# Two-layer modulated transformer trunk with convolution, Fourier, attention and MLP blocks

A Trainium2 kernel in Tile, and a series of changes to it. Each change is traced through the code, then its result is given.

The kernel keeps the residual stream feature-major in SBUF, in three token chunks (512, 512 and 256), and runs two modulated layers over it. The fp32 operands of the large products are split into a high and a low part, and `mm3` adds three products of them in PSUM; the class `Seven` runs the large MLPs as seven block products per unit, with PE order fixed by `in_order`. Norm squares, weight splits and the modulation products run on ACT, DVE and POOL beside the matmuls, many of them called from the `beside`, `todo`, `later` and `fillers` lists. Buffers come from tagged pools with few slots ("ny" has 3, "ps" 8, "wsp" 4, "wraw" 3), and Tile orders reads and writes of each tile. Queries, keys and values go through DRAM to the attention of the second layer, after which a second MLP writes `out`.

## The inputs

The reference program's inputs, by name, type and shape:

~~~text
x: float32 [1, 1024, 1024]
c: float32 [1, 1024]
ctx: float32 [1, 256, 1024]
c_ctx: float32 [1024]
ada_w: float32 [2, 1024, 6144]
ada_b: float32 [2, 6144]
norm_mix_g: float32 [2, 1024]
norm_mlp_g: float32 [2, 1024]
mlp_w1: float32 [2, 1024, 4096]
mlp_w2: float32 [2, 4096, 1024]
ab_w_in: float32 [1, 1024, 2048]
ab_conv_w: float32 [1, 3, 512]
ab_w_out: float32 [1, 1024, 1024]
na_w_qkv: float32 [1, 1024, 3072]
na_q_g: float32 [1, 64]
na_k_g: float32 [1, 64]
na_rpb: float32 [1, 16, 15, 31]
na_w_out: float32 [1, 1024, 1024]
~~~

## The kernel

This version passes the check below. Parts that the changes do not touch are left out, as marked.

~~~python
from contextlib import ExitStack, contextmanager, nullcontext
import concourse.bass as bass
import concourse.tile as tile
from concourse import mybir
from concourse.masks import make_identity
from concourse._compat import with_exitstack
F32 = mybir.dt.float32
F32R = mybir.dt.float32r
BF16 = mybir.dt.bfloat16
AF = mybir.ActivationFunctionType
ALU = mybir.AluOpType
AX = mybir.AxisListType
PSUM = bass.MemoryType.PSUM
DRAM = bass.MemoryType.DRAM
P = 128
D = 1024
DT = 8
NLAT = 1024
NCTX = 256
NTOK = NLAT + NCTX
EPS = 1e-6
CHUNKS = [(0, 512, 0), (512, 512, 0), (1024, 256, 1)]
BIG = -1.0e38
def rev(ap2d, hi, lo):
    if lo == 0:
        return ap2d[:, hi::-1]
    return ap2d[:, hi:lo - 1:-1]
@with_exitstack
def trunk(ctx: ExitStack, tc, x_t, cx_t, vecs, cc, ada, ada_t, w_in, w_out_2, w_fold, w_32, mlp_w1, mlp_w2, w_qkv, na_w_out_2, na_w_out_4, bias_pad,
          dft_lat, dft_ctx, dft_ch, att_mask, out):
    nc = tc.nc
    PE, ACT, DVE, POOL, SP = nc.tensor, nc.scalar, nc.vector, nc.gpsimd, nc.sync
    pp = ctx.enter_context(tc.tile_pool(name="pp", bufs=1))
    wp = ctx.enter_context(tc.tile_pool(name="wp", bufs=4))
    psp = ctx.enter_context(tc.tile_pool(name="psp", bufs=8, space=PSUM))
    dr = ctx.enter_context(tc.tile_pool(name="dr", bufs=1, space=DRAM))
    latest = {}
    @contextmanager
    def in_order(*only):
        traced = nc.cur_bb.bb.instructions
        start = len(traced)
        yield
        for i in traced[start:]:
            if only and i.engine not in only:
                continue
            if i.engine in latest:
                tc.add_manual_dep(i, latest[i.engine], mybir.DependencyInfo(mybir.DependencyClass.NoSync, mybir.DependencyReason.DATA),
                                  reason="in_order")
            latest[i.engine] = i.name
    def bank():
        return psp.tile([P, 512], F32, tag="ps", name="ps")
    waiting = []
    fillers = []
    def after(n, fn):
        waiting.append([n, fn])
    def tick(fill=0):
        for w in waiting:
            w[0] -= 1
        while waiting and min(w[0] for w in waiting) <= 0:
            k = min(range(len(waiting)), key=lambda a: waiting[a][0])
            waiting.pop(k)[1]()
        for _ in range(fill):
            if fillers:
                fillers.pop(0)()
    def flush():
        while waiting or fillers:
            tick(1)
    ident = pp.tile([P, P], F32, name="ident")
    make_identity(nc, ident)
    ones = pp.tile([P, P], F32, name="ones")
    POOL.memset(ones, 1.0)
    def warm(n):
        ps = bank()
        for _ in range(n):
            PE.matmul(ps[:, 0:P], lhsT=ones, rhs=ident, start=True, stop=True)
    def transpose(dst, src, rows=P):
        PE.transpose(dst, src, ident[:rows, :rows])
    vec = pp.tile([P, 160], F32, name="vec")
    SP.dma_start(vec, vecs)
    def ada_bias(l):
        return vec[:, 48 * l:48 * l + 48]
    def gain(which, l):
        return vec[:, 96 + 16 * which + 8 * l:96 + 16 * which + 8 * l + 8]
    def conv_tap(w, j):
        return vec[:, 144 + 4 * w + j:144 + 4 * w + j + 1]
    mods = [pp.tile([P, 48, 2], F32, name=f"mods{l}") for l in range(2)]
    gtile = [[pp.tile([P, DT, 2], F32, name=f"g{l}{k}") for k in range(2)] for l in range(2)]
    ctx5 = ExitStack()
    bp = ctx5.enter_context(tc.tile_pool(name="bigp", bufs=1))
    x_ctx = lambda: bp.tile([P, DT, NCTX], F32, tag="xT2", name="xT2", bufs=1)
    x_all = [pp.tile([P, DT, w], F32, name=f"xT{i}") for i, (_, w, _) in enumerate(CHUNKS[0:2])] + [x_ctx()]
    xT = [[x_all[i][:, d, :] for i in range(3)] for d in range(DT)]
    slot, ntmp = [NTOK], [4]
    def big(name, dt=F32R):
        return bp.tile([P, slot[0]], dt, tag="big", name=name, bufs=24)
    def tmp(dt=F32):
        return bp.tile([P, 512], dt, tag="tmp", name="tmp", bufs=ntmp[0])
    def keep():
        return bp.tile([P, 512], F32, tag="ny", name="ny", bufs=3)
# ... lines 100 to 104 left out
    condT = bp.tile([P, DT, 32], F32, tag="ny", name="condT", bufs=3)
# ... lines 106 to 108 left out
    cond_d = dr.tile([2, D], F32, name="cond_d")
# ... lines 110 to 113 left out
    qk_gain = pp.tile([P, 2], F32, name="qk_gain")
# ... lines 115 to 117 left out
    def ada_issue():
        l, m, kq, dh = ada_next.pop(0)
        raw = wp.tile([P, D], F32, tag="wraw", name="raw", bufs=3)
        SP.dma_start(raw, ada_t[l, m, kq, dh])
        ada_raw.append((l, m, kq, dh, raw))
# ... lines 123 to 137 left out
        def copy():
            ACT.copy(sb, pa)
# ... lines 140 to 150 left out
    def make_gain(l, k, d0=0, d1=DT):
        DVE.scalar_tensor_tensor(
            out=gtile[l][k][:, d0:d1, :], in0=mods[l][:, 24 * k + 8 + d0:24 * k + 8 + d1, :], scalar=1.0,
            in1=gain(k, l)[:, d0:d1].unsqueeze(2).broadcast_to([P, d1 - d0, 2]), op0=ALU.add, op1=ALU.mult)
    junk = bp.tile([P, 256], BF16, name="junk")
    parts = bp.tile([P, 4, DT, 2], F32, name="parts")
    in_cond = {}
    def ada_cond(kq, s):
        if in_cond.get(s, (None,))[0] != kq:
            t = bp.tile([P, 256], F32, tag=f"cond{s}", name="cond_b", bufs=1)
# ... lines 161 to 163 left out
    ada_open = []
    def ada_op():
        if not ada_open:
            if not ada_raw:
                return
            ada_open.extend((ada_raw[0], s, d) for s in range(2) for d in range(4))
        (l, m, kq, dh, raw), s, d = ada_open.pop(0)
        cond_b = ada_cond(kq, s)
        DVE.tensor_tensor_reduce(out=junk, in0=raw[:, d * 256:d * 256 + 256], in1=cond_b, op0=ALU.mult,
                                 op1=ALU.add, scale=1.0, scalar=0.0, accum_out=parts[:, kq, 4 * dh + d, s:s + 1])
        if s == 1 and d == 3:
            ada_raw.pop(0)
        if d == 3:
            nxt = ada_raw[1:] if s == 0 else ada_raw
            if nxt:
                ada_cond(nxt[0][2], s)
            elif ada_next:
                ada_cond(ada_next[0][2], s)
        if (s, d) == (1, 3) and (kq, dh) == ada_last(m):
            mm = mods[l][:, 8 * m:8 * m + 8, :]
            DVE.tensor_tensor(out=parts[:, 0:2], in0=parts[:, 0:2], in1=parts[:, 2:4], op=ALU.add)
            DVE.tensor_tensor(out=mm, in0=parts[:, 0], in1=parts[:, 1], op=ALU.add)
            DVE.tensor_tensor(out=mm, in0=mm, in1=ada_bias(l)[:, 8 * m:8 * m + 8].unsqueeze(2).broadcast_to([P, DT, 2]), op=ALU.add)
            if m % 3 == 1:
                make_gain(l, m // 3)
    def ada_step():
        for _ in range(8):
            ada_op()
    def ada_order(m):
        return [(kq, dh) for kq in (range(4) if m % 2 == 0 else range(3, -1, -1)) for dh in range(2)]
    def ada_last(m):
        return ada_order(m)[-1]
    def ada_filler():
        if ada_raw:
            ada_step()
        if ada_next:
            ada_issue()
    def split_act(dst_hi, dst_lo, src, lo_eng):
        ACT.copy(dst_hi, src)
        lo_eng.tensor_tensor(out=dst_lo, in0=src, in1=dst_hi.bitcast(F32), op=ALU.subtract)
    def pieces(src, n, room=None):
        raw = wp.tile([P, D], F32, tag="wraw", bufs=3, name="raw")
        SP.dma_start(raw[:, 0:512 * n], src)
        ws = []
        for i in range(n):
            w = room() if room else wp.tile([P, 1024], F32R, tag="wsp", name="wsp")
# ... lines 210 to 212 left out
    def folded(src):
        raw = wp.tile([P, D], F32, tag="wraw", bufs=3, name="raw")
# ... lines 215 to 222 left out
    def plan_dense(w, ms):
        plan.append([(w[m], 2) for m in ms])
    def plan_partial(w):
        for m in range(w.shape[0]):
            plan.append([(w[m], 1)])
    def ahead(live):
        while plan and live + sum(len(u) for u in ready) + sum(n for _, n in plan[0]) <= 4:
            ready.append([w for a in plan.pop(0) for w in pieces(*a)])
    def take():
        if not ready:
            ready.append([w for a in plan.pop(0) for w in pieces(*a)])
        u = ready.pop(0)
        ahead(len(u))
        return u
    def mm3(ps, whi, wlo, ahi, alo, first, last):
        PE.matmul(ps, lhsT=whi, rhs=ahi, start=first, stop=False)
        PE.matmul(ps, lhsT=whi, rhs=alo, start=False, stop=False)
        PE.matmul(ps, lhsT=wlo, rhs=ahi, start=False, stop=last)
    def dense(pcs, ci, ahi, alo, ks=(0, DT), ps=None):
        off, w, _ = CHUNKS[ci]
        if ps is None:
            ps = bank()
        for kt in range(*ks):
            pc = pcs[kt // 4]
            q = kt % 4
            mm3(ps[:, :w], pc[:, q * P:q * P + P], pc[:, 512 + q * P:512 + q * P + P],
                ahi[kt][:, off:off + w], alo[kt][:, off:off + w], kt == 0, kt == DT - 1)
        return ps
    def residual(ps, dt, ci, l, k):
        s = CHUNKS[ci][2]
        DVE.scalar_tensor_tensor(out=xT[dt][ci], in0=ps, scalar=mods[l][:, 24 * k + 16 + dt, s:s + 1],
                                 in1=xT[dt][ci], op0=ALU.mult, op1=ALU.add)
    def partial_groups(ahi, alo, l, k, cis, kt, done=None, lag=0):
# ... lines 256 to 258 left out
        state = {}
        def run(m, ci, lo_k, hi_k):
            off, w, _ = CHUNKS[ci]
            if m % nm == 0 and ("m", m // nm) not in state:
                state["m", m // nm] = take()[0]
            pc = state["m", m // nm]
            if (m, ci) not in state:
                state[m, ci] = bank()
            ps = state[m, ci]
            for q in range(lo_k, hi_k):
                o = q * n + (m % nm) * P
                mm3(ps[:, :w], pc[:, o:o + P], pc[:, 512 + o:512 + o + P],
                    ahi[q][:, off:off + w], alo[q][:, off:off + w], q == 0, q == kt - 1)
            if hi_k == kt:
                residual(ps[:, :w], m, ci, l, k)
                if done:
                    done(m, ci)
# ... lines 276 to 285 left out
    def rsqrt_newton(v, y, t):
        return [lambda: ACT.activation(y, v, AF.Abs_reciprocal_sqrt),
                lambda: DVE.scalar_tensor_tensor(out=t, in0=y, scalar=-0.5, in1=y, op0=ALU.mult, op1=ALU.mult),
                lambda: DVE.tensor_tensor(out=t, in0=t, in1=v, op=ALU.mult),
                lambda: DVE.scalar_tensor_tensor(out=y, in0=t, scalar=1.5, in1=y, op0=ALU.add, op1=ALU.mult)]
    eps = pp.tile([P, 1], F32, name="eps")
    POOL.memset(eps, EPS)
    class Norm:
        def __init__(self, l, k, hi, lo, room=None, psum=()):
            self.l, self.k, self.hi, self.lo, self.psum = l, k, hi, lo, psum
            self.acc, self.y = {}, {}
            self.room = room or (lambda ci, which: keep())
        def square(self, dt, ci, eng=DVE):
            w = CHUNKS[ci][1]
            if dt == 0:
                self.acc[ci] = self.room(ci, 0)
                ACT.activation(self.acc[ci][:, :w], xT[dt][ci], AF.Square)
                return
            sq = tmp()
            ACT.activation(sq[:, :w], xT[dt][ci], AF.Square)
            eng.tensor_tensor(out=self.acc[ci][:, :w], in0=self.acc[ci][:, :w], in1=sq[:, :w], op=ALU.add)
        def stat(self, ci, ps=None):
            for step in self.stat_steps(ci, ps):
                step()
# ... lines 310 to 324 left out
        def out(self, dt, ci, on_dve=None):
            for step in self.out_steps(dt, ci, on_dve):
                step()
# ... lines 328 to 338 left out
            def high():
                ACT.activation(a, a, AF.Identity, bias=sh, scale=g)
                ACT.copy(hs, a)
            return (lambda: POOL.tensor_tensor(out=a, in0=x, in1=y, op=ALU.mult), high,
                    lambda: DVE.tensor_tensor(out=ls, in0=a, in1=hs.bitcast(F32), op=ALU.subtract))
        def all_out(self, ci):
            for dt in range(DT):
                self.out(dt, ci)
        def start(self, ci):
            self.stat(ci)
            self.all_out(ci)
# ... lines 350 to 359 left out
    def load_x(ci):
        off, w, s = CHUNKS[ci]
        src = (x_t[:, off:off + w] if s == 0 else cx_t).rearrange("(a p) t -> p a t", p=P)
        for q in range(0, DT, 4):
            SP.dma_start(x_all[ci][:, q:q + 4, :], src[:, q:q + 4, :])
# ... lines 365 to 370 left out
    def load_ada(q):
        cols[q] = ada_quarter(q)
    raw0 = []
    def load_w0(hf):
        for i in range(3 * hf, 3 * hf + 3):
            if i % 2 == 0:
                raw0.append(wp.tile([P, D], F32, tag="wraw", bufs=3, name="raw"))
# ... lines 378 to 398 left out
    def evac_c(j, ci, ps):
        off, w, _ = CHUNKS[ci]
        ax = axs[j]
        DVE.tensor_tensor(out=ax[:, off:off + w], in0=ps[:, :w], in1=ax[:, off:off + w], op=ALU.mult)
    def conv(j, cv=None, spans=((0, NLAT), (NLAT, NCTX))):
        ax, cv = axs[j], cv or big("cv", F32)
        for o, n in spans:
# ... lines 406 to 416 left out
    for j in range(4):
        if j == 0:
            open_ = {}
            w0 = []
            def part(ci, q, g):
                open_[ci, g] = dense(w0[g::3], ci, h_hi, h_lo, (2 * q, 2 * q + 2), open_.get((ci, g)))
                if q == 3 and g < 2:
                    (evac_x, evac_c)[g](0, ci, open_[ci, g])
            def square(ci, dt, eng=DVE):
                off, w, _ = CHUNKS[ci]
                acc = sq[dt % 2][:, off:off + w]
                if dt < 2:
                    ACT.activation(acc, xT[dt][ci], AF.Square)
                    return
                t = big("sq", F32)[:, 0:w]
                ACT.activation(t, xT[dt][ci], AF.Square)
                eng.tensor_tensor(out=acc, in0=acc, in1=t, op=ALU.add)
            def sums(ci):
                off, w, _ = CHUNKS[ci]
                ps = bank()
# ... lines 437 to 446 left out
            def products(q):
                for m in (1, 0):
                    cols[q][0](m)
                cols[q][1]()
            def finish(q):
                cols[q][2]()
            def piece(hf, g):
                i = 3 * hf + g
                w = wp.tile([P, 1024], F32R, tag="wsp", name="wsp") if i < 4 else big("w0")
# ... lines 456 to 589 left out
    tc_ = [bp.tile([P, 512], F32R, tag="ny", name="tc", bufs=3) for _ in range(2)]
# ... lines 591 to 670 left out
    def mixed(dst, src, col):
        hi = tmp(F32R)[r24, 0:src.shape[1]]
        ACT.copy(hi, src)
        DVE.scalar_tensor_tensor(out=dst, in0=hi.bitcast(F32), scalar=vec[r24, col:col + 1], in1=src, op0=ALU.mult, op1=ALU.add)
# ... lines 675 to 713 left out
    def row_32():
        raw = wp.tile([P, D], F32, tag="wraw", bufs=3, name="raw")
# ... lines 716 to 791 left out
    norm.out(7, 2)
    def close_stream(ga, gb, first, norm, wait=0):
        for g in ga:
            g()
        todo = []
        for ci in first:
            todo.append(lambda ci=ci: norm.stat(ci))
            todo.extend(lambda ci=ci, dt=dt: norm.out(dt, ci) for dt in range(DT))
        per = -(-len(todo) // max(1, len(gb) - 1 - wait))
        for i, g in enumerate(gb):
            g()
# ... lines 803 to 809 left out
    def ctx_raw():
        n = len(w_raw)
        if n < 64:
            fc, k = divmod(n, 8)
            w_raw.append(wp.tile([P, D], F32, tag="wraw", bufs=3, name="raw"))
# ... lines 815 to 818 left out
    def ctx_make(ahead_):
        while w_at[0] < 128 and len(w_made) < ahead_:
# ... lines 821 to 823 left out
            w = wp.tile([P, 1024], F32R, tag="wsp", name="wsp")
# ... lines 825 to 834 left out
    def ctx_w():
        ctx_make(4)
        return w_made.pop(0)
# ... lines 838 to 844 left out
    lower, upper = range(0, 4), range(4, 8)
    def whole(hl, eng, t):
        eng.tensor_tensor(out=t, in0=hl[0].bitcast(F32), in1=hl[1].bitcast(F32), op=ALU.add)
        return t
    def parts_of(dst, src, eng):
        for hi, lo, cs in (((dst[0], dst[1], H0),) if not isinstance(dst[0], tuple)
                           else zip(dst[0], dst[1], (slice(0, 256), slice(256, 512)))):
            split_act(hi, lo, src[:, cs], eng)
    def fresh(src):
        w = wp.tile([P, 1024], F32R, tag="wsp", name="wsp")
        split_act(w[:, H0], w[:, H1], src, POOL)
        return w
    def raw_w():
        return wp.tile([P, D], F32, tag="wraw", bufs=3, name="raw")
    def squared(r, uh, ul, src):
        ACT.activation(r, src, AF.Relu)
        ACT.activation(uh, r, AF.Square)
        POOL.tensor_tensor(out=r, in0=r, in1=r, op=ALU.mult)
        DVE.tensor_tensor(out=ul, in0=r, in1=uh.bitcast(F32), op=ALU.subtract)
    def added(ps, s):
        c = tmp()
        DVE.tensor_tensor(out=c, in0=ps, in1=s, op=ALU.add)
        return c
    class Seven:
        def __init__(self, l, hi, lo, units, room, first=(), twice=False):
            self.l, self.hi, self.lo, self.units, self.room = l, hi, lo, units, room
            self.t, self.raws, self.sums, self.made, self.makers, self.beside = {}, {}, {}, [], [], []
            add = self.makers.append
            for i in first:
                for j in range(4):
                    add(lambda i=i, j=j: self.make_down(i, j))
            for i in units:
                add(lambda i=i: fresh(self.raws[i, 0][:, H0]))
                if i > units[0]:
                    for j in range(4):
                        add(lambda i=i, j=j: self.make_down(i - 1, j))
                add(lambda i=i: self.make_s2(i))
                add(lambda i=i: fresh(self.raws[i, 0][:, H1]))
                add(lambda i=i: fresh(self.raws[i, 1][:, H0]))
                add(lambda i=i: self.make_s1(i))
                add(lambda i=i: self.make_a22(i))
                add(lambda i=i: self.make_s4(i))
            for j in (0, 1, 2, 3) * (2 if twice else 1):
                add(lambda j=j: self.make_down(units[-1], j))
        def up_raw(self, i, j):
            if i in self.units:
                self.raws[i, j] = raw_w()
                SP.dma_start(self.raws[i, j], mlp_w1[self.l][2 * i + j])
        def down_raw(self, i, j):
            r = self.raws["d", i, j] = raw_w()
            src = mlp_w2[self.l, i // 2, 4 * j:4 * j + 4, :, 256 * (i % 2):256 * (i % 2) + 256]
            SP.dma_start(r.rearrange("p (m c) -> p m c", m=4), src.rearrange("m p c -> p m c"))
# ... lines 897 to 916 left out
        def make_s1(self, i):
            self.up_raw(i + 1, 0)
            return fresh(self.sums.pop(i))
        def make_a22(self, i):
            w = fresh(self.raws.pop((i, 1))[:, H1])
            self.down_raw(i, 0)
            return w
        def make_s4(self, i):
            w = fresh(self.raws.pop((i, 0))[:, H0])
            self.down_raw(i, 1)
            return w
        def make(self, n):
            while self.makers and len(self.made) < n:
                self.made.append(self.makers.pop(0)())
        def next_w(self):
            self.make(4)
            return self.made.pop(0)
        def quarter(self, kts, cs):
            return [(self.hi[kt][:, cs], self.lo[kt][:, cs]) for kt in kts]
        def product(self, ps, bs, first):
            w = self.next_w()
            for kt, (bh, bl) in enumerate(bs):
                wh, wl = w[:, kt * P:kt * P + P], w[:, 512 + kt * P:512 + kt * P + P]
                for n, (a, b) in enumerate(((wh, bh), (wh, bl), (wl, bh))):
                    for p, cs in ((b, H0),) if not isinstance(b, tuple) else zip(b, (slice(0, 256), slice(256, 512))):
                        PE.matmul(ps[:, cs], lhsT=a, rhs=p, start=(first and kt == 0 and n == 0), stop=(kt == 3 and n == 2),
                                  skip_group_check=True)
        def head(self, i):
            a = bank()
            self.product(a, self.quarter(lower, H0), True)
            s1 = keep()
            ACT.copy(s1, a)
            return a, s1
        def tail(self, i, head, beside=()):
            a, s1 = head
            beside = list(beside)
            step = lambda: beside.pop(0)() if beside else None
            us = self.room(i)
            b, c, u2, u3 = bank(), bank(), keep(), keep()
            part = lambda n, cs: (us[n][0][:, cs], us[n][1][:, cs])
            self.product(b, self.t["t2"], True)
            step()
            DVE.tensor_tensor(out=u2, in0=b, in1=s1, op=ALU.add)
            self.product(a, self.quarter(upper, H0), False)
            step()
            squared(tmp(), *part(0, H0), a)
            self.product(b, self.quarter(lower, H1), False)
            step()
            DVE.tensor_tensor(out=u3, in0=b, in1=s1, op=ALU.add)
            self.product(c, self.t["t1"], True)
            step()
            c22 = added(c, u3)
            squared(c22, *part(1, H1), c22)
            self.product(b, self.t["t4"], False)
            step()
            c21 = added(b, s1)
            squared(c21, *part(1, H0), c21)
            self.product(c, self.quarter(upper, H1), False)
            c12 = added(c, u2)
            squared(c12, *part(0, H1), c12)
            return us
        def group(self, us, w, m, ci):
            cs = (H0, H1)[ci]
            ps = bank()
            for kt in range(2):
                o = 256 * (m % 2) + P * kt
                mm3(ps, w[:, o:o + P], w[:, 512 + o:512 + o + P], us[kt][0][:, cs], us[kt][1][:, cs], kt == 0, kt == 1)
            residual(ps, m, ci, self.l, 1)
        def down(self, us, done=None, beside=()):
            beside = list(beside)
            for j in range(0, 4, 2):
                w = [self.next_w(), self.next_w()]
                for ci in range(2):
                    for q in range(4):
                        self.group(us, w[q // 2], 2 * j + q, ci)
                        if done:
                            done(2 * j + q, ci)
                        if beside and q % 2:
                            beside.pop(0)()
        def down_by_chunk(self, us, done, beside):
            beside = list(beside)
            for ci in range(2):
                for m in range(DT):
                    if m % 2 == 0:
                        w = self.next_w()
                    self.group(us, w, m, ci)
                    done(m, ci)
                    for f in beside.pop(0) if beside else ():
                        f()
        def run(self, last):
            with in_order(mybir.EngineType.PE):
                head = self.head(self.units[0])
                for i in self.units:
                    us = self.tail(i, head, self.beside if i + 1 not in self.units else ())
                    if i + 1 in self.units:
                        head = self.head(i + 1)
                        self.between(i, us)
                    else:
                        last(us)
        def between(self, i, us):
            self.down(us)
        def minus(self, p, b, t):
            DVE.tensor_tensor(out=p, in0=b[0].bitcast(F32), in1=t, op=ALU.subtract)
            DVE.tensor_tensor(out=p, in0=p, in1=b[1].bitcast(F32), op=ALU.add)
        def sums_12(self, kt, t1, t2, room=tmp):
            b11, b12, b22 = (self.quarter([k], cs)[0] for k, cs in ((kt, H0), (kt, H1), (kt + 4, H1)))
            f = {}
            def first():
                f[0] = room()
                whole(b11, POOL, f[0])
            def second():
                f[1] = bank()
                self.minus(f[1], b12, f[0])
            def third():
                parts_of(t1, f[1], DVE)
            def fourth():
                f[2] = bank()
                ACT.copy(f[0], f[1])
                self.minus(f[2], b22, f[0])
            def fifth():
                parts_of(t2, f[2], DVE)
                self.t.setdefault("t1", []).append(t1)
                self.t.setdefault("t2", []).append(t2)
            return [first, second, third, fourth, fifth]
        def sums_12_plain(self, kt, t1, t2):
            f11, f12, f22 = tmp(), tmp(), tmp()
            for f, k, cs, e in ((f11, kt, H0, POOL), (f12, kt, H1, DVE), (f22, kt + 4, H1, POOL)):
                whole(self.quarter([k], cs)[0], e, f)
            DVE.tensor_tensor(out=f11, in0=f12, in1=f11, op=ALU.subtract)
            parts_of(t1, f11, DVE)
            DVE.tensor_tensor(out=f22, in0=f22, in1=f11, op=ALU.subtract)
            parts_of(t2, f22, DVE)
            self.t.setdefault("t1", []).append(t1)
            self.t.setdefault("t2", []).append(t2)
        def sum_3(self, kt, room=tmp):
            b12, b22 = self.quarter([kt], H1)[0], self.quarter([kt + 4], H1)[0]
            f = {}
            def first():
                f[0] = room()
                whole(b12, POOL, f[0])
            def second():
                f[1] = bank()
                self.minus(f[1], b22, f[0])
            return [first, second, lambda: parts_of(b12, f[1], DVE)]
        def sum_4(self, kt, t4, room=tmp):
            f2, p = room(), bank()
            whole(self.t["t2"][kt], POOL, f2)
            self.minus(p, self.quarter([kt + 4], H0)[0], f2)
            parts_of(t4, p, DVE)
            self.t.setdefault("t4", []).append(t4)
    def halves(t):
        return t[:, H0], t[:, H1]
    a_hi, a_lo = [], []
    spare = {(0, 1): 0, (1, 0): 2, (1, 1): 4}
    def room1(ci, which):
        if (ci, which) == (2, 0):
            return big("acc", F32)
        k = spare.get((ci, which))
        return keep() if k is None else x_all[2][:, k:k + 2, :].rearrange("p a b -> p (a b)")
    norm1 = Norm(1, 0, a_hi, a_lo, room1, psum=(0, 1))
    wide = [big(f"w{i}") for i in range(8)]
    free = lambda tiles: tuple(t[:, F0] for t in tiles)
    x2_d = dr.tile([P, DT * NCTX], F32, name="x2_d")
    x2 = []
    def room0(i):
        if i == 15:
            return [(wide[6], wide[7]), (big("uh"), big("ul"))]
        if i == 0:
            x2.append(bp.tile([P, 2 * NLAT], F32R, tag="xT2", name="u2", bufs=1))
        return [(wide[6], wide[7]), (x2[0][:, 0:NLAT], x2[0][:, NLAT:2 * NLAT])]
    s0 = Seven(0, m_hi, m_lo, range(16), room0, twice=True)
    s0_t1 = [halves(wide[4]), halves(wide[5]), halves(wide[6]), halves(wide[7])]
    beside0 = [None] * 3
# ... lines 1090 to 1095 left out
    for kt in range(4):
        beside0 += s0.sum_3(kt, keep)
    def beside_step():
        f = beside0.pop(0) if beside0 else None
        if f:
            f()
    off2, w2, _ = CHUNKS[2]
    for fc in range(8):
        uh, ul = wide[0:4], wide[4:8]
        for f in range(4):
            ps = dense([ctx_w()], 2, m_hi, m_lo, (0, 4))
            dense([None, ctx_w()], 2, m_hi, m_lo, (4, 8), ps)
            r, q = tmp()[:, 0:w2], ps[:, :w2]
            ACT.activation(r, q, AF.Relu)
            ACT.activation(uh[f][:, F0], r, AF.Square)
            DVE.scalar_tensor_tensor(out=q, in0=q, scalar=0.0, in1=r, op0=ALU.max, op1=ALU.mult)
            DVE.tensor_tensor(out=ul[f][:, F0], in0=q, in1=uh[f][:, F0].bitcast(F32), op=ALU.subtract)
            beside_step()
        for m in range(DT):
            w = ctx_w()
            ps = bank()[:, :w2]
            for q in range(4):
                mm3(ps, w[:, P * q:P * q + P], w[:, 512 + P * q:512 + P * q + P], uh[q][:, F0], ul[q][:, F0], q == 0, q == 3)
# ... lines 1119 to 1127 left out
    while beside0:
        beside_step()
    s0.make(2)
    SP.dma_start(x2_d, x_all[2].rearrange("p a b -> p (a b)"))
    for kt in (2, 3):
        t1 = free(wide[4 * kt - 8:4 * kt - 6]), free(wide[4 * kt - 6:4 * kt - 4])
        for n in range(2):
            for i in range(2):
                ACT.copy(t1[n][i], s0_t1[kt][n][:, 256 * i:256 * i + 256].bitcast(F32))
        s0.t["t1"][kt] = t1
    ada_next.extend((1, m) + o for m in range(6) for o in ada_order(m))
    def between0(i, us):
        def ada(n):
            if ada_raw:
                for _ in range(n):
                    ada_op()
        two = i < 6
        s0.down(us, (lambda m, ci: (ada_issue() if (m, ci) == (4, 0) or two and (m, ci) == (4, 1) else None,
                                    ada(2 if two else 1) if m > 3 and (m, ci) > (4, 0) else None)) if i < 15 else None)
        if i == 14:
            x_all[2] = x_ctx()
            for d in range(DT):
                xT[d][2] = x_all[2][:, d, :]
            SP.dma_start(x_all[2].rearrange("p a b -> p (a b)"), x2_d)
    def last0(us):
        a_hi.extend(big(f"ah{d}") for d in range(DT))
        a_lo.extend(big(f"al{d}") for d in range(DT))
        norm1.stat(2)
        todo = [[lambda d=d: norm1.out(d, 2, True) for d in (2 * k, 2 * k + 1)] for k in range(4)]
        todo += [[] for _ in range(7)] + [[lambda: norm1.stat(0)]] + [[lambda d=d: norm1.out(d, 0)] for d in range(4)]
        s0.down_by_chunk(us, lambda m, ci: norm1.square(m, ci, POOL if m % 2 and ci else DVE), todo)
    s0.beside = [lambda: None] * 3 + [lambda k=k: [norm1.square(d, 2) for d in range(4 * k, 4 * k + 4)] for k in range(2)]
    s0.between = between0
    s0.run(last0)
    def ada_ops(n):
        def run():
            if not ada_raw and ada_next:
                ada_issue()
            if len(ada_raw) == 1 and ada_next:
                ada_issue()
            for _ in range(n):
                ada_op()
        return run
    fillers.extend([ada_ops(5)] * (-(-8 * len(ada_next + ada_raw) // 5) + 1))
    q_d = dr.tile([8, 2, P, NLAT], F32R, name="q_d")
    k_d = dr.tile([8, 2, P, NTOK], F32R, name="k_d")
    v_d = dr.tile([NTOK, D], F32, name="v_d")
    def load_qkv(u, kind, kts):
        ws = []
        for kt in kts:
            if kt % 2 == 0:
                raw2 = wp.tile([P, D], F32, tag="wraw", bufs=3, name="raw")
                SP.dma_start(raw2.rearrange("p (a b) -> p a b", a=2), w_qkv[kind, u, kt:kt + 2].rearrange("a p n -> p a n"))
            raw = raw2[:, 512 * (kt % 2):512 * (kt % 2) + 512]
            wt = wp.tile([P, 1024], F32R, tag="wsp", name="wsp") if kt < 4 else big("wq")
            split_act(wt[:, 0:512], wt[:, 512:1024], raw, POOL)
            ws.append(wt)
        return ws
    def raw_tile(n, dt=F32):
        return wp.tile([P, D], dt, tag="wraw", bufs=3, name="raw")[:, 0:n]
    def load_bias(tb, h):
        base = bias_pad[h:h + 1, 0:1]
        SP.dma_start(tb.rearrange("p a b -> p (a b)"), bass.AP(tensor=base.tensor, offset=base.offset, ap=[[31, 16], [1, 8], [1, 16 * 31]]))
# ... lines 1191 to 1196 left out
    def query_blocks(qs, qn_):
        ACT.copy(qs.rearrange("p (c i j) -> p i c j", c=8, i=16)[:, ::-1, :, ::-1],
                 qn_.rearrange("p (i c j) -> p i c j", i=16, c=8))
# ... lines 1200 to 1209 left out
    def first_keys():
# ... lines 1211 to 1214 left out
        t = [wp.tile([P, 1024], F32R, tag="wsp", name="wsp") for _ in range(3)]
        pl = wp.tile([P, 1024], F32, tag="wsp", name="wsp")
# ... lines 1217 to 1222 left out
    def window(t):
        if t == 0:
            return 0, 2, 384
        if t == 7:
            return 6, 2, 640
        return t - 1, 3, 0
    cur = {}
    early = {}
    def room(tag, n, bufs):
        if early.get(tag):
            return early[tag].pop(0)
        return ap.tile([P, n], F32, tag=tag, name=tag, bufs=bufs)
    def scores(h, k):
# ... lines 1236 to 1263 left out
        for e in range(2):
            n = window(2 * k + e)[1] * P
            p = room("p", 640, 6)
            ACT.activation(p[:, 0:n], sbs[e][:, 0:n], AF.Exp, bias=mx[:, 6 + e:7 + e], accum_out=sums[:, e:e + 1])
            ACT.activation(p[:, n:n + 256], sc[:, e * 256:e * 256 + 256], AF.Exp, bias=mx[:, 6 + e:7 + e], accum_out=sums[:, 2 + e:3 + e])
            ps_.append(p)
        cur["p", h, k] = ps_, sums
    def scale_p(h, k):
        ps_, sums = cur["p", h, k]
        DVE.tensor_tensor(out=sums[:, 4:6], in0=sums[:, 0:2], in1=sums[:, 2:4], op=ALU.add)
        DVE.reciprocal(sums[:, 4:6], sums[:, 4:6])
        for e, eng in ((0, DVE), (1, POOL)):
            n = window(2 * k + e)[1] * P + 256
            eng.tensor_scalar(out=ps_[e][:, 0:n], in0=ps_[e][:, 0:n], scalar1=sums[:, 4 + e:5 + e], scalar2=0.0, op0=ALU.mult, op1=ALU.add)
    outs = lambda ci, d0, d1: [lambda d=d: norm1.out(d, ci) for d in range(d0, d1)]
    later = {0: outs(0, 4, 6), 1: outs(0, 6, 8), 2: [lambda: norm1.stat(1)] + outs(1, 0, 1), 3: outs(1, 1, 3), 4: outs(1, 3, 5), 5: outs(1, 5, 8)}
    units = [(u, kind) for u in range(2) for kind in (1, 0, 2)]
    ws = load_qkv(*units[0], range(8))
    for n, (u, kind) in enumerate(units):
        tiles = [8, 9, 0, 1, 2, 3, 4, 5, 6, 7] if n == 0 else [0, 1, 2, 3] + ([] if kind == 0 else [8, 9]) + [4, 5, 6, 7]
        nxt = []
        for i, tt in enumerate(tiles):
            ps = bank()
            for kt in range(DT):
                ah = a_hi[kt][:, tt * P:(tt + 1) * P]
                al = a_lo[kt][:, tt * P:(tt + 1) * P]
                wh, wl = ws[kt][:, 0:512], ws[kt][:, 512:1024]
                PE.matmul(ps, lhsT=ah, rhs=wh, start=(kt == 0), stop=False)
# ... lines 1292 to 1301 left out
            if n + 1 == len(units) and i == len(tiles) - 2:
                sm = bp.tile([P, 24], F32, tag="sm", name="sm", bufs=2)
                early.update(mx=[sm[:, 0:8]], sums=[sm[:, 8:14]], sb=[keep()[:, 0:384] for _ in range(2)])
                scores(0, 0)
            if n + 1 == len(units) and i == 3:
                ACT.activation(bp.tile([P, 24], F32, tag="sm", name="sm", bufs=2)[:, 0:1], ones[:, 0:1], AF.Exp)
# ... lines 1308 to 1312 left out
            if kind == 2:
                vt = tmp()
                ACT.copy(vt, ps)
                if n + 1 == len(units) and i == len(tiles) - 1:
                    scale_p(0, 0)
                (ACT if n + 1 == len(units) else SP).dma_start(v_d[tt * P:(tt + 1) * P, u * 512:u * 512 + 512], vt)
                continue
            sq = tmp()
            ACT.activation(sq, ps, AF.Square)
            sm = bp.tile([P, 24], F32, tag="sm", name="sm", bufs=2)
            ss, yy, ee = sm[:, 0:8], sm[:, 8:16], sm[:, 16:24]
            DVE.tensor_reduce(out=ss, in_=sq.rearrange("p (h d) -> p h d", d=64), axis=AX.X, op=ALU.add)
            DVE.tensor_scalar(out=ss, in0=ss, scalar1=1.0 / 64, scalar2=EPS, op0=ALU.mult, op1=ALU.add)
            for step in rsqrt_newton(ss, yy, ee):
                step()
            qn = x_all[2][:, 2 * (0, 2, 3)[i]:2 * (0, 2, 3)[i] + 2, :].rearrange("p a b -> p (a b)") if n == 0 and i < 3 else keep()
            DVE.tensor_tensor(out=qn.rearrange("p (h d) -> p h d", d=64), in0=ps.rearrange("p (h d) -> p h d", d=64),
                              in1=yy.unsqueeze(2).broadcast_to([P, 8, 64]), op=ALU.mult)
            def turn(qn=qn, kind=kind, u=u, tt=tt):
                pt = bank()
                for q in range(4):
                    transpose(pt[:, q * P:(q + 1) * P], qn[:, q * P:(q + 1) * P])
                th_, tl_ = tmp(F32R), tmp(F32R)
                gg = qk_gain[:, kind:kind + 1]
                ACT.activation(th_, pt, AF.Identity, scale=gg)
                DVE.scalar_tensor_tensor(out=tl_, in0=pt, scalar=gg, in1=th_.bitcast(F32), op0=ALU.mult, op1=ALU.subtract)
                dst = q_d if kind == 0 else k_d
                for hl, src in enumerate((th_, tl_)):
                    SP.dma_start(dst[u * 4:u * 4 + 4, hl, :, tt * P:(tt + 1) * P].rearrange("a p t -> p a t").bitcast(F32),
                                 src.rearrange("p (a t) -> p a t", a=4).bitcast(F32))
            after(4 if n == 0 and i < 3 else 2, turn)
        ws = nxt
    flush()
    ctx5.close()
# ... lines 1347 to 1353 left out
    op_ = ctx.enter_context(tc.tile_pool(name="op", bufs=4, reuse_waits="tile"))
    ap = ctx7.enter_context(tc.tile_pool(name="atp", bufs=2, reuse_waits="tile"))
    maskt = ap.tile([P, 896], F32, name="maskt", bufs=1)
    def load_v(pr):
        vt = ap.tile([P, 10, P], F32, tag="vt", name="vt")
# ... lines 1359 to 1363 left out
    def load_keys(h):
        pr, e = divmod(h, 2)
        kht = ap.tile([P, NTOK], F32R, tag="kh", name="kh", bufs=2)
        klt = ap.tile([P, NTOK], F32R, tag="kl", name="kl", bufs=2)
# ... lines 1368 to 1370 left out
    def load_tb(h):
        tb = ap.tile([P, 16, 31], F32, tag="tb", name="tb", bufs=2)
        load_bias(tb, h)
        return tb
    def load_head(h, tb=None):
# ... lines 1376 to 1378 left out
        qn_ = raw_tile(NLAT) if h > 1 else ap.tile([P, NLAT], F32, tag="q1", name="q1", bufs=1)
        SP.dma_start(qn_, q_d[pr, :, e * 64:e * 64 + 64, :].rearrange("n d t -> d n t").bitcast(F32))
        return qn_, tb, load_keys(h)
    def queries(ld):
        qn_, tb, keys = ld
        qs = ap.tile([P, NLAT], F32R, tag="qs", name="qs", bufs=2)
        bm = ap.tile([P, 896], F32, tag="bm", name="bm", bufs=2)
# ... lines 1386 to 1388 left out
    def turn_p(h, k):
        pts, _ = cur.pop(("p", h, k))
        pT = [ap.tile([P, 640], F32, tag="pT", name="pT", bufs=4) for _ in range(2)]
# ... lines 1392 to 1403 left out
    def values(h, k):
# ... lines 1405 to 1420 left out
        if e == 0:
            cur["o"] = [op_.tile([P, NLAT], F32R, tag=t, name=t) for t in ("oh", "ol")]
        oh, ol = cur["o"]
        rows = slice(64 * e, 64 * e + 64)
        ou = ap.tile([P, NLAT], F32, tag="ou", name="ou", bufs=2)
# ... lines 1426 to 1474 left out
    bp = ctx6.enter_context(tc.tile_pool(name="bigp2", bufs=1, reuse_waits="tile"))
# ... lines 1476 to 1479 left out
    close_stream(partial_groups(o_hi[6:], o_lo[6:], 1, 0, (0,), 2, done=norm.square, lag=3),
                 partial_groups(o_hi[4:], o_lo[4:], 1, 0, (1,), 4, done=lambda m, ci: norm.square(m, ci, POOL if m % 2 else DVE)), (0,), norm, wait=2)
    s1 = Seven(1, m_hi, m_lo, range(2, 16), lambda i: [(big("uh"), big("ul")) for _ in range(2)], first=range(2))
    hh, hl = m_hi, m_lo
    def up(pcs, ci, uh, ul, between=None):
        off, w, _ = CHUNKS[ci]
        ps = dense(pcs, ci, hh, hl)
        if between:
            between()
        cs = slice(off, off + w)
        squared(tmp(), uh[:, cs], ul[:, cs], ps)
    def beside_up(kt):
        if kt > 1:
            s1.down_raw(0, kt - 2)
        s1.sums_12_plain(kt, *(halves(op_.tile([P, NLAT], F32R, tag=g, name=g)) for g in ("oh", "ol")))
    uh = [big("uh") for _ in range(4)]
    ul = [big("ul") for _ in range(4)]
    pcs = take()
    pcs += [w for a in plan.pop(0) for w in pieces(*a, lambda: big("wq")[:, 0:1024])]
    for ci in range(2):
        for i in range(3):
            w = pcs[2 * i:2 * i + 2]
            if (ci, i) == (0, 0):
                up(w, ci, uh[i], ul[i], lambda: norm.stat(1))
                norm.all_out(1)
            else:
# ... lines 1506 to 1512 left out
    def store(m, ci):
        off, w, _ = CHUNKS[ci]
        SP.dma_start(out[m * P:(m + 1) * P, off:off + w], xT[m][ci])
    us = list(zip(uh, ul))
    steps = [f for kt in range(4) for f in s1.sum_3(kt)] + [lambda kt=kt: s1.sum_4(kt, halves(big("t4"))) for kt in range(4)]
    s1.down(us[:2], None, steps[:8])
    s1.down(us[2:], None, steps[8:])
    s1.run(lambda us: s1.down(us, store))
    ctx6.close()
_INS = ["x", "c", "ctx", "c_ctx", "ada_w", "ada_b", "norm_mix_g", "norm_mlp_g", "mlp_w1", "mlp_w2",
# ... lines 1523 to 1558 left out
def laid_out(inp):
# ... lines 1560 to 1563 left out
    parts = [cols(inp["ada_b"]), cols(inp["norm_mix_g"]), cols(inp["norm_mlp_g"]), cols(inp["c"]), cols(inp["c_ctx"]),
             cols(inp["ab_conv_w"]), np.tile(inp["na_q_g"].reshape(-1, 1), (2, 1)), np.tile(inp["na_k_g"].reshape(-1, 1), (2, 1))]
    parts = np.concatenate(parts, 1)
    vecs[:, :parts.shape[1]] = parts
    def tall(w):
        return c(w.reshape(8, P, -1, P).transpose(2, 1, 0, 3).reshape(-1, P, 8 * P))
    def flat(w, kt):
        n = 512 // kt
        return c(w.reshape(kt, P, D // n, n).transpose(2, 1, 0, 3).reshape(-1, P, 512))
# ... lines 1573 to 1603 left out
def kernel(**inputs):
# ... lines 1605 to 1611 left out
    for name, a in laid_out({n: _np.asarray(inputs[n]) for n in _INS}).items():
        arrays[f"in_{name}_dram"] = a
        args.append(nc.dram_tensor(f"in_{name}_dram", a.shape, _mybir.dt.from_np(a.dtype), kind="ExternalInput").ap())
    out = nc.dram_tensor("out_0_dram", (D, NLAT), _mybir.dt.float32, kind="ExternalOutput").ap()
# ... lines 1616 to 1620 left out
~~~

## The check

Each version is built for the chip and then run in the instruction-level simulator with its race detector on. The run must end, and the outputs must be finite and agree with the reference within bounds. A version can fail by a data race (a PSUM bank conflict among them), a semaphore race, a deadlock, NaN or inf, wrong values, a read of memory that it has not written, or a refusal by the build. The simulator fills memory that was never written with NaN and refuses most reads of bytes that still belong to an earlier tile. Tile gives a tile its slot at its first write; tiles of one tag take their slots in the order in which the code first writes them, while other ready work may be reordered; a deadlock over slots is found when the kernel is built.

## Change 1, to the kernel above

~~~diff
--- before.py
+++ after.py
@@ -1038,16 +1038,6 @@
                 self.t.setdefault("t1", []).append(t1)
                 self.t.setdefault("t2", []).append(t2)
             return [first, second, third, fourth, fifth]
-        def sums_12_plain(self, kt, t1, t2):
-            f11, f12, f22 = tmp(), tmp(), tmp()
-            for f, k, cs, e in ((f11, kt, H0, POOL), (f12, kt, H1, DVE), (f22, kt + 4, H1, POOL)):
-                whole(self.quarter([k], cs)[0], e, f)
-            DVE.tensor_tensor(out=f11, in0=f12, in1=f11, op=ALU.subtract)
-            parts_of(t1, f11, DVE)
-            DVE.tensor_tensor(out=f22, in0=f22, in1=f11, op=ALU.subtract)
-            parts_of(t2, f22, DVE)
-            self.t.setdefault("t1", []).append(t1)
-            self.t.setdefault("t2", []).append(t2)
         def sum_3(self, kt, room=tmp):
             b12, b22 = self.quarter([kt], H1)[0], self.quarter([kt + 4], H1)[0]
             f = {}
@@ -1069,8 +1059,6 @@
     a_hi, a_lo = [], []
     spare = {(0, 1): 0, (1, 0): 2, (1, 1): 4}
     def room1(ci, which):
-        if (ci, which) == (2, 0):
-            return big("acc", F32)
         k = spare.get((ci, which))
         return keep() if k is None else x_all[2][:, k:k + 2, :].rearrange("p a b -> p (a b)")
     norm1 = Norm(1, 0, a_hi, a_lo, room1, psum=(0, 1))
@@ -1152,11 +1140,10 @@
     def last0(us):
         a_hi.extend(big(f"ah{d}") for d in range(DT))
         a_lo.extend(big(f"al{d}") for d in range(DT))
-        norm1.stat(2)
         todo = [[lambda d=d: norm1.out(d, 2, True) for d in (2 * k, 2 * k + 1)] for k in range(4)]
         todo += [[] for _ in range(7)] + [[lambda: norm1.stat(0)]] + [[lambda d=d: norm1.out(d, 0)] for d in range(4)]
-        s0.down_by_chunk(us, lambda m, ci: norm1.square(m, ci, POOL if m % 2 and ci else DVE), todo)
-    s0.beside = [lambda: None] * 3 + [lambda k=k: [norm1.square(d, 2) for d in range(4 * k, 4 * k + 4)] for k in range(2)]
+        s0.down_by_chunk(us, lambda m, ci: norm1.square(m, ci, POOL if m % 2 else DVE), todo)
+    s0.beside = [lambda k=k: [norm1.square(d, 2) for d in (2 * k, 2 * k + 1)] for k in range(4)] + [lambda: norm1.stat(2)]
     s0.between = between0
     s0.run(last0)
     def ada_ops(n):
@@ -1491,7 +1478,8 @@
     def beside_up(kt):
         if kt > 1:
             s1.down_raw(0, kt - 2)
-        s1.sums_12_plain(kt, *(halves(op_.tile([P, NLAT], F32R, tag=g, name=g)) for g in ("oh", "ol")))
+        for f in s1.sums_12(kt, *(halves(op_.tile([P, NLAT], F32R, tag=g, name=g)) for g in ("oh", "ol"))):
+            f()
     uh = [big("uh") for _ in range(4)]
     ul = [big("ul") for _ in range(4)]
     pcs = take()
~~~

The change deletes sums_12_plain in favour of sums_12 in beside_up, puts chunk 2's accumulator in keep(), spreads norm1's chunk-2 squares and stat(2) over s0.beside, and sends odd squares to POOL. Two things are to be checked: whether sums_12's PSUM tiles fit the eight banks beside up(), and whether the three "ny" slots serve that accumulator with tail's s1, u2 and u3 under in_order.

`sums_12` takes one `tmp()` and two `bank()` tiles, and `up` holds one bank, so three of eight "ps" slots are in use. DVE writes those two banks, ACT and DVE read them, and no matmul stands in the five steps. This place holds.

`s1` of unit 15 holds one "ny" slot from `head`. The first `step()` stands before u2's write and now calls `norm1.square(0, 2)`, whose accumulator takes the second slot; u2 takes the third. u3 is the fourth, written from b and s1. `self.product(b, self.t["t4"], False)` must not change b before that read.

`c21 = added(b, s1)`, the last reader of s1, needs that product; `c12 = added(c, u2)` needs a product that `in_order` puts behind it. The accumulator lives until `norm1.stat(2)`, called behind the t4 product; its sum across partitions, which the Trainium skill's "VectorE: DVE Perf Modes" denies to VectorE, is PE work and is held there too. u3 waits on three holders, and each waits on u3.

Verdict: it deadlocks.

Result: the version deadlocked.

~~~text
DeadlockException: Deadlock detected!
Tile cond_b_12220 (needed by I-12221, InstDMACopy from kernel.py::161) is waiting for a slot of tag 'cond0' of pool 'bigp' (bufs=1); all of that tag's slots are held by cond_b_12041.
Tile cond_b_12291 (needed by I-12292, InstDMACopy from kernel.py::161) is waiting for a slot of tag 'cond1' of pool 'bigp' (bufs=1); all of that tag's slots are held by cond_b_12110.
Tile ny_11215 (needed by I-11288, InstTensorTensor from kernel.py::965) is waiting for a slot of tag 'ny' (without tag= or offset=, a tile's tag is its name) of pool 'bigp' (bufs=3); all of that tag's slots are held by ny_11049, ny_11214, ny_11231.
Tile raw_11658 (needed by I-11659, InstDMACopy from kernel.py::1167) is waiting for a slot of tag 'wraw' of pool 'wp' (bufs=3); all of that tag's slots are held by raw_11240, raw_11268, raw_11650.
[cut]
~~~

## Change 2, to the kernel above

~~~diff
--- before.py
+++ after.py
@@ -1052,28 +1052,25 @@
             b12, b22 = self.quarter([kt], H1)[0], self.quarter([kt + 4], H1)[0]
             f = {}
             def first():
-                f[0] = room()
-                whole(b12, POOL, f[0])
-            def second():
-                f[1] = bank()
-                self.minus(f[1], b22, f[0])
-            return [first, second, lambda: parts_of(b12, f[1], DVE)]
-        def sum_4(self, kt, t4, room=tmp):
-            f2, p = room(), bank()
-            whole(self.t["t2"][kt], POOL, f2)
-            self.minus(p, self.quarter([kt + 4], H0)[0], f2)
-            parts_of(t4, p, DVE)
+                f[0], f[1] = room(), room()
+                whole(b12, DVE, f[0])
+                whole(b22, POOL, f[1])
+            return [first, lambda: POOL.tensor_tensor(out=f[0], in0=f[1], in1=f[0], op=ALU.subtract), lambda: parts_of(b12, f[0], DVE)]
+        def sum_4(self, kt, t4):
+            f21, f2 = tmp(), tmp()
+            whole(self.quarter([kt + 4], H0)[0], POOL, f21)
+            whole(self.t["t2"][kt], DVE, f2)
+            POOL.tensor_tensor(out=f21, in0=f21, in1=f2, op=ALU.subtract)
+            parts_of(t4, f21, DVE)
             self.t.setdefault("t4", []).append(t4)
     def halves(t):
         return t[:, H0], t[:, H1]
     a_hi, a_lo = [], []
     spare = {(0, 1): 0, (1, 0): 2, (1, 1): 4}
     def room1(ci, which):
-        if (ci, which) == (2, 0):
-            return big("acc", F32)
         k = spare.get((ci, which))
         return keep() if k is None else x_all[2][:, k:k + 2, :].rearrange("p a b -> p (a b)")
-    norm1 = Norm(1, 0, a_hi, a_lo, room1, psum=(0, 1))
+    norm1 = Norm(1, 0, a_hi, a_lo, room1)
     wide = [big(f"w{i}") for i in range(8)]
     free = lambda tiles: tuple(t[:, F0] for t in tiles)
     x2_d = dr.tile([P, DT * NCTX], F32, name="x2_d")
@@ -1105,10 +1102,11 @@
         for f in range(4):
             ps = dense([ctx_w()], 2, m_hi, m_lo, (0, 4))
             dense([None, ctx_w()], 2, m_hi, m_lo, (4, 8), ps)
-            r, q = tmp()[:, 0:w2], ps[:, :w2]
-            ACT.activation(r, q, AF.Relu)
+            t = tmp()
+            r, q = t[:, 0:w2], t[:, w2:2 * w2]
+            ACT.activation(r, ps[:, :w2], AF.Relu)
             ACT.activation(uh[f][:, F0], r, AF.Square)
-            DVE.scalar_tensor_tensor(out=q, in0=q, scalar=0.0, in1=r, op0=ALU.max, op1=ALU.mult)
+            ACT.activation(q, r, AF.Square)
             DVE.tensor_tensor(out=ul[f][:, F0], in0=q, in1=uh[f][:, F0].bitcast(F32), op=ALU.subtract)
             beside_step()
         for m in range(DT):
~~~

The change rebuilds sum_3 and sum_4 on SBUF tiles, moves chunk 2's accumulator to keep(), drops norm1's psum argument, and squares the context chunk's activations on ACT. Two things are to be checked: whether the "ny" slots suffice for sum_3's pairs and that accumulator, and whether each x_all[2] slice that room1 gives norm1 stays unshared with qn while either is still to be read.

`sum_3` takes two `room()` tiles in `first`, and its three steps are popped in turn; none of them needs a tile of the next pair, so the three "ny" slots serve one pair after another. In the last `tail` the accumulator is first written in the fourth `step()`, behind s1, u2 and u3; `c22 = added(c, u3)`, the last reader of u3, needs no accumulator, so a slot comes free. This place holds.

`self.acc[ci] = self.room(ci, 0)` makes `which` 0 the accumulator, which leaves 1 for the norm's y. Without `psum=(0, 1)`, y of chunk 0 lies in `x_all[2][:, 0:2]`. At n = 0, i = 0, qn is `2 * (0, 2, 3)[0]`, again 0:2, and DVE writes it there. `later[1]` is `outs(0, 6, 8)`, traced at i = 1, and reads y after that write.

Tile sees one tile and simply orders that read behind qn. Rows 6 and 7 of chunk 0 are multiplied by normalized keys. Chunk 1's y and qn of i = 1 share 4:6 as well, met later, since `stat(1)` has key 2.

Verdict: it gives wrong values.

Result: the version gave wrong values.

~~~text
output 0 (1, 1024, 1024): relative error 2.069e+01 (under 2e-2 is asked for); farthest at (0, 33, 287): -280181.9375 for -6104.1416015625
~~~

## Change 3, to the kernel above

~~~diff
--- before.py
+++ after.py
@@ -1038,16 +1038,6 @@
                 self.t.setdefault("t1", []).append(t1)
                 self.t.setdefault("t2", []).append(t2)
             return [first, second, third, fourth, fifth]
-        def sums_12_plain(self, kt, t1, t2):
-            f11, f12, f22 = tmp(), tmp(), tmp()
-            for f, k, cs, e in ((f11, kt, H0, POOL), (f12, kt, H1, DVE), (f22, kt + 4, H1, POOL)):
-                whole(self.quarter([k], cs)[0], e, f)
-            DVE.tensor_tensor(out=f11, in0=f12, in1=f11, op=ALU.subtract)
-            parts_of(t1, f11, DVE)
-            DVE.tensor_tensor(out=f22, in0=f22, in1=f11, op=ALU.subtract)
-            parts_of(t2, f22, DVE)
-            self.t.setdefault("t1", []).append(t1)
-            self.t.setdefault("t2", []).append(t2)
         def sum_3(self, kt, room=tmp):
             b12, b22 = self.quarter([kt], H1)[0], self.quarter([kt + 4], H1)[0]
             f = {}
@@ -1155,7 +1145,7 @@
         norm1.stat(2)
         todo = [[lambda d=d: norm1.out(d, 2, True) for d in (2 * k, 2 * k + 1)] for k in range(4)]
         todo += [[] for _ in range(7)] + [[lambda: norm1.stat(0)]] + [[lambda d=d: norm1.out(d, 0)] for d in range(4)]
-        s0.down_by_chunk(us, lambda m, ci: norm1.square(m, ci, POOL if m % 2 and ci else DVE), todo)
+        s0.down_by_chunk(us, lambda m, ci: norm1.square(m, ci, POOL if m % 2 else DVE), todo)
     s0.beside = [lambda: None] * 3 + [lambda k=k: [norm1.square(d, 2) for d in range(4 * k, 4 * k + 4)] for k in range(2)]
     s0.between = between0
     s0.run(last0)
@@ -1491,7 +1481,8 @@
     def beside_up(kt):
         if kt > 1:
             s1.down_raw(0, kt - 2)
-        s1.sums_12_plain(kt, *(halves(op_.tile([P, NLAT], F32R, tag=g, name=g)) for g in ("oh", "ol")))
+        for f in s1.sums_12(kt, *(halves(op_.tile([P, NLAT], F32R, tag=g, name=g)) for g in ("oh", "ol"))):
+            f()
     uh = [big("uh") for _ in range(4)]
     ul = [big("ul") for _ in range(4)]
     pcs = take()
~~~

The change deletes sums_12_plain, has beside_up run the five steps of sums_12 at once, and gives POOL the odd-row norm1 squares of both chunks in last0. Two things are to be checked: whether each accumulator and square that POOL adds lies in SBUF, and whether sums_12's two bank() tiles and its reused f[0] get slots, in order, beside the bank that up() holds.

`square` takes its accumulator from `self.room(ci, 0)`. For chunk 0, `spare.get((0, 0))` is None and `keep()` gives an SBUF tile; for chunk 1 it is `x_all[2][:, 2:4]`, also SBUF. The addend is `tmp()`, SBUF too, and `psum` does not enter `square`. GpSimd has no PSUM access by the Trainium skill's "PSUM — Partial Sum Buffer", and none is asked for. m = 0 is ACT's write; DVE and POOL then alternate on one tile, which Tile orders.

In `sums_12`, POOL writes only f[0], a `tmp()`. `minus` on DVE writes f[1]; its second line has one PSUM input, p, and one SBUF input. `parts_of` reads f[1] through ACT and DVE, then `ACT.copy(f[0], f[1])` reuses f[0] after `minus` has read it, and f[2] is made and split likewise.

With the bank in `up`, three of eight slots are held. Every reader of f[1] and f[2] is traced inside the five steps, on ACT or DVE, so both banks come back without any later tile.

Verdict: it passes the check.

Result: the version passed the check.

## Change 4, to the kernel above

~~~diff
--- before.py
+++ after.py
@@ -1340,7 +1340,7 @@
                 for hl, src in enumerate((th_, tl_)):
                     SP.dma_start(dst[u * 4:u * 4 + 4, hl, :, tt * P:(tt + 1) * P].rearrange("a p t -> p a t").bitcast(F32),
                                  src.rearrange("p (a t) -> p a t", a=4).bitcast(F32))
-            after(4 if n == 0 and i < 3 else 2, turn)
+            after(4 if n == 0 and i < 4 else 2, turn)
         ws = nxt
     flush()
     ctx5.close()
@@ -1491,7 +1491,8 @@
     def beside_up(kt):
         if kt > 1:
             s1.down_raw(0, kt - 2)
-        s1.sums_12_plain(kt, *(halves(op_.tile([P, NLAT], F32R, tag=g, name=g)) for g in ("oh", "ol")))
+        for f in s1.sums_12(kt, *(halves(op_.tile([P, NLAT], F32R, tag=g, name=g)) for g in ("oh", "ol"))):
+            f()
     uh = [big("uh") for _ in range(4)]
     ul = [big("ul") for _ in range(4)]
     pcs = take()
@@ -1514,9 +1515,8 @@
         off, w, _ = CHUNKS[ci]
         SP.dma_start(out[m * P:(m + 1) * P, off:off + w], xT[m][ci])
     us = list(zip(uh, ul))
-    steps = [f for kt in range(4) for f in s1.sum_3(kt)] + [lambda kt=kt: s1.sum_4(kt, halves(big("t4"))) for kt in range(4)]
-    s1.down(us[:2], None, steps[:8])
-    s1.down(us[2:], None, steps[8:])
+    s1.down(us[:2], None, [lambda kt=kt: [f() for f in s1.sum_3(kt)] for kt in range(4)])
+    s1.down(us[2:], None, [lambda kt=kt: s1.sum_4(kt, halves(big("t4"))) for kt in range(4)])
     s1.run(lambda us: s1.down(us, store))
     ctx6.close()
 _INS = ["x", "c", "ctx", "c_ctx", "ada_w", "ada_b", "norm_mix_g", "norm_mlp_g", "mlp_w1", "mlp_w2",
~~~

The change delays a fourth turn by four ticks, runs sums_12 in beside_up, and regroups sum_3 and sum_4 as four whole steps per s1.down. Two things are to be checked: whether the three "ny" slots cover every qn from its write to its delayed turn, and whether the banks taken by sums_12, sum_3 and sum_4 are released without waiting on a later tile of tag "ps".

At n = 0 the qn of i = 0, 1 and 2 lie in `x_all[2]` at 0:2, 4:6 and 6:8, so the first from `keep()` is i = 3, whose `turn` now counts four ticks. The qn of i = 3, 4 and 5 can fill the three "ny" slots, and the next write then needs one back. The `turn` of i = 4 still counts two. Of the "ny" tiles it reads only its own qn; it writes one bank and two `tmp` tiles, and ends in DMAs; it needs nothing from the waiting qn. The waiting tile's sq is freed by `DVE.tensor_reduce` before qn is written. So a slot returns even while i = 3 is kept longer.

`sums_12` takes two banks, `sum_3` and `sum_4` one each, and `group` one, out of eight. `minus` writes on DVE, `parts_of` reads on ACT and DVE, and `residual` reads on DVE; no matmul reads a bank. All three `sum_3` steps run within one entry, so its readers are traced before the next `group`. `down` pops `beside` eight times, which covers four entries in each call.

Verdict: it passes the check.

Result: the version passed the check.

## Change 5, on top of change 3

~~~diff
--- before.py
+++ after.py
@@ -868,7 +868,7 @@
     class Seven:
         def __init__(self, l, hi, lo, units, room, first=(), twice=False):
             self.l, self.hi, self.lo, self.units, self.room = l, hi, lo, units, room
-            self.t, self.raws, self.sums, self.made, self.makers, self.beside = {}, {}, {}, [], [], []
+            self.t, self.raws, self.sums, self.made, self.makers = {}, {}, {}, [], []
             add = self.makers.append
             for i in first:
                 for j in range(4):
@@ -947,28 +947,21 @@
             s1 = keep()
             ACT.copy(s1, a)
             return a, s1
-        def tail(self, i, head, beside=()):
+        def tail(self, i, head):
             a, s1 = head
-            beside = list(beside)
-            step = lambda: beside.pop(0)() if beside else None
             us = self.room(i)
             b, c, u2, u3 = bank(), bank(), keep(), keep()
             part = lambda n, cs: (us[n][0][:, cs], us[n][1][:, cs])
             self.product(b, self.t["t2"], True)
-            step()
             DVE.tensor_tensor(out=u2, in0=b, in1=s1, op=ALU.add)
             self.product(a, self.quarter(upper, H0), False)
-            step()
             squared(tmp(), *part(0, H0), a)
             self.product(b, self.quarter(lower, H1), False)
-            step()
             DVE.tensor_tensor(out=u3, in0=b, in1=s1, op=ALU.add)
             self.product(c, self.t["t1"], True)
-            step()
             c22 = added(c, u3)
             squared(c22, *part(1, H1), c22)
             self.product(b, self.t["t4"], False)
-            step()
             c21 = added(b, s1)
             squared(c21, *part(1, H0), c21)
             self.product(c, self.quarter(upper, H1), False)
@@ -1007,7 +1000,7 @@
             with in_order(mybir.EngineType.PE):
                 head = self.head(self.units[0])
                 for i in self.units:
-                    us = self.tail(i, head, self.beside if i + 1 not in self.units else ())
+                    us = self.tail(i, head)
                     if i + 1 in self.units:
                         head = self.head(i + 1)
                         self.between(i, us)
@@ -1059,8 +1052,6 @@
     a_hi, a_lo = [], []
     spare = {(0, 1): 0, (1, 0): 2, (1, 1): 4}
     def room1(ci, which):
-        if (ci, which) == (2, 0):
-            return big("acc", F32)
         k = spare.get((ci, which))
         return keep() if k is None else x_all[2][:, k:k + 2, :].rearrange("p a b -> p (a b)")
     norm1 = Norm(1, 0, a_hi, a_lo, room1, psum=(0, 1))
@@ -1142,11 +1133,10 @@
     def last0(us):
         a_hi.extend(big(f"ah{d}") for d in range(DT))
         a_lo.extend(big(f"al{d}") for d in range(DT))
-        norm1.stat(2)
-        todo = [[lambda d=d: norm1.out(d, 2, True) for d in (2 * k, 2 * k + 1)] for k in range(4)]
-        todo += [[] for _ in range(7)] + [[lambda: norm1.stat(0)]] + [[lambda d=d: norm1.out(d, 0)] for d in range(4)]
+        todo = [[lambda d=d: norm1.square(d, 2) for d in range(4 * k, 4 * k + 4)] for k in range(2)]
+        todo += [[], [], [lambda: norm1.stat(2)]] + [[lambda d=d: norm1.out(d, 2, True) for d in (2 * k, 2 * k + 1)] for k in range(4)]
+        todo += [[], [], [], [], [lambda: norm1.stat(0)]] + [[lambda d=d: norm1.out(d, 0)] for d in range(2)]
         s0.down_by_chunk(us, lambda m, ci: norm1.square(m, ci, POOL if m % 2 else DVE), todo)
-    s0.beside = [lambda: None] * 3 + [lambda k=k: [norm1.square(d, 2) for d in range(4 * k, 4 * k + 4)] for k in range(2)]
     s0.between = between0
     s0.run(last0)
     def ada_ops(n):
@@ -1266,7 +1256,7 @@
             n = window(2 * k + e)[1] * P + 256
             eng.tensor_scalar(out=ps_[e][:, 0:n], in0=ps_[e][:, 0:n], scalar1=sums[:, 4 + e:5 + e], scalar2=0.0, op0=ALU.mult, op1=ALU.add)
     outs = lambda ci, d0, d1: [lambda d=d: norm1.out(d, ci) for d in range(d0, d1)]
-    later = {0: outs(0, 4, 6), 1: outs(0, 6, 8), 2: [lambda: norm1.stat(1)] + outs(1, 0, 1), 3: outs(1, 1, 3), 4: outs(1, 3, 5), 5: outs(1, 5, 8)}
+    later = {0: outs(0, 2, 5), 1: outs(0, 5, 8), 3: [lambda: norm1.stat(1)] + outs(1, 0, 2), 4: outs(1, 2, 5), 5: outs(1, 5, 8)}
     units = [(u, kind) for u in range(2) for kind in (1, 0, 2)]
     ws = load_qkv(*units[0], range(8))
     for n, (u, kind) in enumerate(units):
@@ -1315,7 +1305,7 @@
             DVE.tensor_scalar(out=ss, in0=ss, scalar1=1.0 / 64, scalar2=EPS, op0=ALU.mult, op1=ALU.add)
             for step in rsqrt_newton(ss, yy, ee):
                 step()
-            qn = x_all[2][:, 2 * (0, 2, 3)[i]:2 * (0, 2, 3)[i] + 2, :].rearrange("p a b -> p (a b)") if n == 0 and i < 3 else keep()
+            qn = keep()
             DVE.tensor_tensor(out=qn.rearrange("p (h d) -> p h d", d=64), in0=ps.rearrange("p (h d) -> p h d", d=64),
                               in1=yy.unsqueeze(2).broadcast_to([P, 8, 64]), op=ALU.mult)
             def turn(qn=qn, kind=kind, u=u, tt=tt):
@@ -1330,7 +1320,7 @@
                 for hl, src in enumerate((th_, tl_)):
                     SP.dma_start(dst[u * 4:u * 4 + 4, hl, :, tt * P:(tt + 1) * P].rearrange("a p t -> p a t").bitcast(F32),
                                  src.rearrange("p (a t) -> p a t", a=4).bitcast(F32))
-            after(4 if n == 0 and i < 3 else 2, turn)
+            after(4 if n == 0 and i < 4 else 2, turn)
         ws = nxt
     flush()
     ctx5.close()
@@ -1505,9 +1495,8 @@
         off, w, _ = CHUNKS[ci]
         SP.dma_start(out[m * P:(m + 1) * P, off:off + w], xT[m][ci])
     us = list(zip(uh, ul))
-    steps = [f for kt in range(4) for f in s1.sum_3(kt)] + [lambda kt=kt: s1.sum_4(kt, halves(big("t4"))) for kt in range(4)]
-    s1.down(us[:2], None, steps[:8])
-    s1.down(us[2:], None, steps[8:])
+    s1.down(us[:2], None, [lambda kt=kt: [f() for f in s1.sum_3(kt)] for kt in range(4)])
+    s1.down(us[2:], None, [lambda kt=kt: s1.sum_4(kt, halves(big("t4"))) for kt in range(4)])
     s1.run(lambda us: s1.down(us, store))
     ctx6.close()
 _INS = ["x", "c", "ctx", "c_ctx", "ada_w", "ada_b", "norm_mix_g", "norm_mlp_g", "mlp_w1", "mlp_w2",
~~~

The change drops tail's beside steps, moves norm1's chunk-2 work into last0's todo, shifts later, keeps every qn in keep(), and regroups s1's sums. Two things are to be checked: whether norm1.out reads x_all[2][:, 2:4] before chunk 1's accumulator overwrites it, and whether three "ny" slots serve four successive qn tiles whose turns each wait four ticks.

`down_by_chunk` calls `done(m, ci)` and then pops one `todo` entry per group. `norm1.out` of d = 2 and 3 for chunk 2 is the seventh entry, at ci = 0, m = 6. Chunk 1's accumulator, `x_all[2][:, 2:4]`, is first written by `norm1.square(0, 1)` after the ninth group. The reads are traced first, and Tile makes the write wait. The ninth entry reads only d = 6 and 7, outside 2:4.

qn of i = 0, 1 and 2 take the three "ny" slots, and the write of i = 3 waits for one. The `turn` of i = 0 reads its own qn and takes one bank and two `tmp` tiles. Nothing in it needs qn of i = 3, and the waiting tile's sq is freed by its `DVE.tensor_reduce`, so the slot comes back.

`todo` calls `norm1.out(d, 0)` for d = 0 and 1, and `later` for 2 to 4 and 5 to 7, before tile 0 at i = 2. Chunk 1's eight are traced at keys 3 to 5, before tile 4 at i = 6.

Verdict: it passes the check.

Result: the version passed the check.
